# A change to a kernel

A Trainium2 kernel in raw Bass. Each change is traced through the code before it is run; then its result is given, and at the end why.

## The inputs

From the reference program:

~~~python
D_MODEL = 1024
BATCH = 1
SEQ = 256
DEPTH = 1
MEM_LEN = 256
HEAD_DIM = 64
MIX_WIDTH = D_MODEL
DA_WIDTH = MIX_WIDTH // 2
SB_WIDTH = MIX_WIDTH - DA_WIDTH
DA_HEADS = DA_WIDTH // (2 * HEAD_DIM)
DA_V = 2 * HEAD_DIM
SB_HEADS = SB_WIDTH // HEAD_DIM
DA_Q_COLS = DA_HEADS * 2 * HEAD_DIM
DA_K_COLS = DA_HEADS * 2 * HEAD_DIM
DA_V_COLS = DA_HEADS * DA_V
SB_COLS = SB_HEADS * HEAD_DIM
IN_COLS = DA_Q_COLS + DA_K_COLS + DA_V_COLS + 3 * SB_COLS
ROT_DIM = HEAD_DIM // 4
ROPE_THETA = 500000.0
X_HEADS = 4
X_HEAD_DIM = D_MODEL // X_HEADS
D_FF = 4 * D_MODEL
Q_BLOCK = 128
EPS = 1e-6
ROPE_THETA_2 = 10000.0
NORM_EPS = 1e-6
NEG = -1e30
NSA_HEADS = 12
NSA_KV_GROUPS = 3
NSA_HPG = NSA_HEADS // NSA_KV_GROUPS
CMP_BLOCK = 32
CMP_STRIDE = 16
CMP_HIDDEN = 256
SLC_BLOCK = 64
SLC_TOPK = 16
WIN_SIZE = 512
SLC_Q_BLOCK = 64
WIN_Q_BLOCK = 128
DIL_PAIRS = ((128, 1), (512, 4), (2048, 16))
DIL_GROUPS = len(DIL_PAIRS)
DIL_HPG = 4
DIL_HEADS = DIL_GROUPS * DIL_HPG
def setup_inputs(seed=0):
    out = dict(first_inputs(seed))
    for name, value in second_inputs(seed + 1).items():
        if name != "x":
            out[name + "_2"] = value
    return out
def setup_inputs(seed=0):
    import zlib
    import numpy as np
    out = dict(_drawn_inputs(seed))
    spreads = {}
    factors = {'lambda_k1': 3.127,
     'lambda_q2': 3.306,
     'g_subln': 4.834,
     'g_cross': 8.0,
     'g_mem': 8.0,
     'g_mlp': 3.211,
     'norm1_g_2': 7.557,
     'q_norm_a_2': 8.0,
     'k_norm_cmp_2': 8.0,
     'k_norm_slc_2': 8.0,
     'k_norm_win_2': 8.0,
     'cmp_k_pos_2': 5.913,
     'q_norm_b_2': 8.0,
     'k_norm_b_2': 8.0,
     'norm2_g_2': 8.825,
     'cmp_v_pos_2': 6.064}
    for name, (base, spread) in spreads.items():
        noise = np.random.default_rng([zlib.crc32(name.encode()), seed]).standard_normal(out[name].shape)
        drawn = base * np.exp(spread * noise) if base else spread * noise
        out[name] = __import__('jax').numpy.asarray(drawn.astype(out[name].dtype))
    for name, factor in factors.items():
        out[name] = (out[name] * factor).astype(out[name].dtype)
    return out
~~~

## The kernel

This version passes the check below. Parts that the changes do not touch are left out, as marked.

~~~python
import math
from contextlib import ExitStack
import numpy as np
import concourse.bass as bass
from concourse import mybir
D = 1024
S = 256
P = 128
NT = S // P
KT = D // P
HD = 64
EPS = 1e-6
# ... lines 13 to 20 left out
C_ID, C_TRI, C_ONE = 0, 128, 256
# ... lines 22 to 25 left out
C_SMALL = 644
C_CAUS, C_STR, C_DIL = 644, 772, 900
C_ALL = C_DIL + 3 * 384
# ... lines 29 to 56 left out
def build(nc, a, out):
# ... lines 58 to 60 left out
    with ctx:
        def sb(name, shape, dt=f32):
            return ctx.enter_context(nc.sbuf_tensor(name, shape, dt))
        def sem(name):
            return ctx.enter_context(nc.semaphore(name))
        RAW = [sb(f"raw{i}", [P, 2048]) for i in range(3)]
        HI = [sb(f"w_hi{i}", [P, 4096], f32r) for i in range(2)]
        LO = [sb(f"w_lo{i}", [P, 4096], f32r) for i in range(2)]
        XH = [sb(f"x_hi{i}", [P, 2048], f32r) for i in range(2)]
        XL = [sb(f"x_lo{i}", [P, 2048], f32r) for i in range(2)]
        xn = sb("xn", [P, NT, D])
        h = sb("h", [P, NT, D])
        gbuf = [sb(f"gain{i}", [P, D]) for i in range(2)]
        cst = sb("cst", [P, C_SMALL])
        mbf = sb("mbf", [P, P + C_ALL - C_SMALL], bf16)
        AR = sb("arena", [P, 16712])
        ST = sb("small", [P, 1710])
# ... lines 78 to 80 left out
        def small(n):
            st_at[0] += n
            assert st_at[0] <= 1710, st_at[0]
            return ST[:, st_at[0] - n:st_at[0]]
        def bank(b, n=1):
            return PS[:, 512 * b:512 * (b + n)]
        ident = cst[:, C_ID:C_ID + P]
        tri = cst[:, C_TRI:C_TRI + P]
        negones = cst[:, C_ONE:C_ONE + P]
        identb = mbf[:, 0:P]
        def maskb(col, n):
            return mbf[:, P + col - C_SMALL:P + col - C_SMALL + n]
        u_qa, u_ka, u_va, u_vs = (AR[:, 1024 * i:1024 * i + 1024].rearrange("p (t c) -> p t c", t=NT)
                                  for i in range(4))
        qaT, kaT, qsT, ksT = (AR[:, 4096 + 1024 * i:5120 + 1024 * i] for i in range(4))
# ... lines 96 to 101 stand in the diff
        comb1 = AR[:, 15872:16384]
        sq1 = AR[:, 12288:13312]
        qxT = AR[:, 0:2048]
        u2 = AR[:, 0:2 * GM].rearrange("p (t c) -> p t c", t=NT)
        qT = AR[:, 8520:10056]
        kT = AR[:, 10056:11592]
        qbT = AR[:, 11592:13128]
        kbT = AR[:, 13128:14664]
        kdup = [AR[:, 11592:12360], AR[:, 12360:13128]]
        cdup = AR[:, 13128:14664]
        kc2 = AR[:, 11592:13128]
        AT = AR[:, 13128:14568]
# ... lines 114 to 122 left out
        sqb = xn[:, :, :].rearrange("p t c -> p (t c)")[:, 0:1536]
        eps = small(1)
        marks = small(40)
        ss_n, y0_n, nr_n = small(14), small(14), small(14)
        t_nr1, t_nr2 = small(48), small(48)
        rstd_n = small(14)
        r45 = small(2)
        rB, diag = AR[:, 15688:15944], AR[:, 15944:16200]
        den, nmx = small(160), small(160)
        coef = small(4)
        lamv = AR[:, 14848:15104]
        lamp = AR[:, 15104:15232]
# ... lines 135 to 140 stand in the diff
        ang = small(32)
        rn = small(32)
        scs = small(32)
        rp = AR[:, 14336:14848]
        gq = small(6 * 64)
        T1, T2 = gbuf[1][:, 256:384], gbuf[1][:, 384:512]
        ss_h, y0_h, rs_h = small(24), small(24), small(24)
        pe2 = small(32)
        vecs = small(128)
        w2sb = sb("w2sb", [P, 2, 2, 64])
        sgn = small(72)
        smax = small(24)
# ... lines 153 to 162 left out
        scb = gbuf[1][:, 512:872]
        raw_loaded = [sem(f"raw_loaded{i}") for i in range(3)]
        x_loaded, mem_loaded, cst_loaded = sem("x_loaded"), sem("mem_loaded"), sem("cst_loaded")
        msk_loaded, misc_loaded = sem("msk_loaded"), sem("misc_loaded")
        gain_loaded = [sem(f"gain_loaded{i}") for i in range(7)]
        out_stored = sem("out_stored")
# ... lines 169 to 174 stand in the diff
        evac_done = sem("evac_done")
        tb_done = sem("tb_done")
        tb_hi = sem("tb_hi")
        tb_evac = sem("tb_evac")
        xn_ready = sem("xn_ready")
        norm_sq = sem("norm_sq")
        norm_used = sem("norm_used")
        src_ready = sem("src_ready")
        masks_ready = sem("masks_ready")
        rope_arg = sem("rope_arg")
# ... lines 185 to 212 left out
        rb_done, rb_taken = sem("rb_done"), sem("rb_taken")
# ... lines 214 to 217 left out
        strips, halves = [], []
# ... lines 219 to 223 left out
        def row_strip(parts, x, k0, first=False, last=False, mode="acc"):
# ... lines 225 to 250 left out
        MLP1 = len(strips)
# ... lines 252 to 362 left out
        def den_of(n):
            u = units[n]
            if u["kind"] == "dil":
# ... lines 366 to 369 left out
        def z_bank(j):
            return bank(4 + 2 * (j % 2), 2).rearrange("p (h x) -> p h x", h=2)[:, :, 0:384]
        def wide(x):
            return x.rearrange("p (h x) -> p h x", h=2)
        def scores_of(n):
# ... lines 375 to 381 stand in the diff
            v = v if len(v.shape) == 1 else v[0]
            return v.partition_broadcast(P)
        def raw_wait(eng, n):
            eng.wait_ge(raw_loaded[n % 3], 16 * (n // 3 + 1))
# ... lines 386 to 394 stand in the diff
            misc.append((gsub, a["g_subln"][0].partition_broadcast(P)))
            for n, name in enumerate(("q_norm_a_2", "k_norm_slc_2", "k_norm_win_2", "q_norm_b_2",
# ... lines 397 to 402 left out
            misc.insert(0, (posi[:, :], a["positions"][0].rearrange("(t p) -> p t", p=P)))
            gains_at = {18: 2, 26: 3, 36: 4, 38: 5, half_of[IN2 + 13][0]: 6}
# ... lines 405 to 411 stand in the diff
                if n in gains_at:
                    g = gains_at[n]
                    sp.wait_ge(norm_used, g - 1)
                    if g == 6:
                        sp.wait_ge(gates_in, 2)
                    sp.dma_start(gbuf[g % 2][:, :], gain_src(g)).then_inc(gain_loaded[g], 16)
                if n >= 3:
                    if n - 3 < 2:
                        sp.wait_ge(lo_first, n - 2)
                    if n - 3 == 0:
                        sp.wait_ge(lo_done, 1)
                    elif n - 3 == 1:
                        pass
                    elif n - 3 == RAW_W1:
                        sp.wait_ge(raw_used, 1)
# ... lines 427 to 438 stand in the diff
            for b in range(4):
                t, c = b // 2, slice(512 * (b % 2), 512 * (b % 2) + 512)
                sp.wait_ge(res_done, b + 1)
                sp.dma_start(out[0, P * t:P * t + P, c], h[:, t, c]).then_inc(out_stored, 16)
            sp.wait_ge(out_stored, 64)
        @block.gpsimd
        def _(pool):
            for s in range(NS):
# ... lines 447 to 459 left out
                for q, n in enumerate(half_of[s]):
# ... lines 461 to 463 left out
                    for i, (c0, c1) in enumerate(parts):
                        pool.wait_ge(hi_done, 3 * s + 2 * q + i + 1)
                        for d0 in range(c0, c1, 512):
                            d1 = min(d0 + 512, c1)
                            x = nc.gpsimd.tensor_tensor(LO[s % 2][:, 2048 * q + d0:2048 * q + d1], RAW[n % 3][:, d0:d1],
                                                        HI[s % 2][:, 2048 * q + d0:2048 * q + d1].bitcast(f32),
                                                        ALU.subtract)
                        if i == len(parts) - 1:
                            x.then_inc(lo_done, 1)
        @block.scalar
        def _(act):
            chain = [0]
            def link(ins):
                chain[0] += 1
# ... lines 478 to 485 stand in the diff
                                              accum_out=ss_n[:, 2 * i + t:2 * i + t + 1]))
                c = slice(2 * i, 2 * i + 2)
                link(nc.scalar.activation(nr_n[:, c], ss_n[:, c], ACT.Ln, scale=1.0 / D, bias=eps))
                nc.scalar.activation(y0_n[:, c], nr_n[:, c], ACT.Exp, scale=-0.5).then_inc(norm_sq, 1)
            strip_n = [0]
            def hi(s, part=None):
                assert s == strip_n[0]
                strip_n[0] += part != 0
                if s >= 2 and part != 1:
                    act.wait_ge(strip_done, s - 1)
                for q, n in enumerate(half_of[s]):
                    if part is not None and q != part:
                        continue
                    raw_wait(act, n)
                    for c0, c1 in pieces(q, halves[n][1]):
                        nc.scalar.activation(HI[s % 2][:, 2048 * q + c0:2048 * q + c1], RAW[n % 3][:, c0:c1],
                                             ACT.Copy).then_inc(hi_done, 1)
            tb = [0]
            fill = [0]
            def fill_hi():
                buf, done = FILLS[fill[0]]
                act.wait_ge(strip_done, done)
                for b in range(4):
                    t, kh = b // 2, b % 2
                    act.wait_ge(tb_done, tb[0] + 1)
                    dst = XH[buf][:, 1024 * kh:1024 * kh + 1024].rearrange("p (k u) -> p k u", u=S)
                    src = bank(4 + tb[0] % 4).rearrange("p (k u) -> p k u", u=P)
                    nc.scalar.activation(dst[:, :, P * t:P * t + P], src, ACT.Copy).then_inc(tb_hi, 1)
                    tb[0] += 1
                fill[0] += 1
            def exps(n):
# ... lines 517 to 523 left out
                for i in range(last + 1):
                    c = slice(u["w"] * i, u["w"] * i + u["w"])
                    x = nc.scalar.activation(u["pr"][n % 2][:, c], sc[:, i // per, i % per, :], ACT.Exp,
                                             bias=nm[:, i // per, i % per:i % per + 1],
                                             accum_out=dn[:, i // per, i % per:i % per + 1])
                    if i == last:
# ... lines 530 to 544 stand in the diff
            nc.scalar.activation(scs, ang, ACT.Sin).then_inc(rope_sin, 1)
# ... lines 546 to 552 stand in the diff
            hi(7)
            for n in range(U_X):
                exps(n)
                if n >= 4:
                    hi(8, n - 4)
            for half in range(2):
                if half == 0:
                    hi(9, 0)
                js = (2 * half, 2 * half + 1)
# ... lines 562 to 570 left out
                if half == 0:
                    act.wait_ge(sub_sq, 1)
                    link(nc.scalar.activation(y0_s, ss_s, ACT.Ln, scale=1.0 / P, bias=eps))
                    nc.scalar.activation(y0_s, y0_s, ACT.Exp, scale=-0.5).then_inc(sub_y0, 1)
# ... lines 575 to 597 left out
            def mlp(base, a0, abuf, before):
                for i in range(2, 16):
                    hi(base + i)
                    for j in range(8):
                        if up_strip(0, j) == i - 2:
                            act.wait_ge(sq_ready, a0 + j + 1)
                            act.wait_ge(strip_done, down_strip(base, j - 2) + 1 if j >= 2 else before)
                            c = slice(1024 * (j % 2), 1024 * (j % 2) + 1024)
                            nc.scalar.activation(XH[abuf][:, c], act_q, ACT.Copy).then_inc(a_hi, 1)
# ... lines 607 to 615 left out
            def head_stats(i, col, heads):
# ... lines 617 to 623 left out
                nc.scalar.activation(y0_h[:, 0:m], y0_h[:, 0:m], ACT.Exp, scale=-0.5).then_inc(hn_y0, 1)
            hi(IN2 + 3)
            act.wait_ge(evac_done, strips[IN2 + 1]["evac"])
# ... lines 627 to 629 left out
            act.wait_ge(evac_done, strips[IN2 + 3]["evac"])
# ... lines 631 to 634 left out
            nc.scalar.activation(sgn, sgn, ACT.Exp, scale=-1.0).then_inc(sg_exp, 1)
# ... lines 636 to 640 left out
            nc.scalar.activation(y0_h[0:15, 0:3], y0_h[0:15, 0:3], ACT.Exp, scale=-0.5).then_inc(kc_y0, 1)
            act.wait_ge(evac_done, strips[IN2 + 5]["evac"])
            head_stats(3, QB, 12)
            hi(IN2 + 8)
            act.wait_ge(evac_done, strips[IN2 + 6]["evac"])
# ... lines 646 to 679 left out
        def _(dve):
# ... lines 681 to 684 left out
            def link(ins):
                chain[0] += 1
                ins.then_inc(dve_step, 1)
                dve.wait_ge(dve_step, chain[0])
            def signal(sm, n):
                cell = marks[:, marked[0]:marked[0] + 1]
                marked[0] += 1
                assert marked[0] <= marks.shape[1]
                V.tensor_copy(cell, eps).then_inc(sm, n)
            def newton(r, ss, y0, width):
                n = ss.shape[1]
                p = ss.shape[0]
                m, q = t_nr1[0:p, 0:n], t_nr2[0:p, 0:n]
                V.tensor_scalar(m, ss, 1.0 / width, EPS, ALU.mult, ALU.add).then_inc(dve_step, 1)
                chain[0] += 1
                link(V.scalar_tensor_tensor(q, y0, -0.5, y0, ALU.mult, ALU.mult))
                link(V.tensor_tensor(q, q, m, ALU.mult))
                link(V.scalar_tensor_tensor(r, q, 1.5, y0, ALU.add, ALU.mult))
            def bc(ap, shape):
# ... lines 704 to 721 stand in the diff
                for b in range(4):
                    t, kh = b // 2, b % 2
                    dve.wait_ge(tb_hi, 4 * fill[0] + b + 1)
                    c = slice(1024 * kh, 1024 * kh + 1024)
                    dst = XL[buf][:, c].rearrange("p (k u) -> p k u", u=S)[:, :, P * t:P * t + P]
                    sub = XH[buf][:, c].bitcast(f32).rearrange("p (k u) -> p k u", u=S)[:, :, P * t:P * t + P]
                    src = bank(4 + tb[0] % 4).rearrange("p (k u) -> p k u", u=P)
                    V.tensor_tensor(dst, src, sub, ALU.subtract).then_inc(tb_evac, 1)
                    tb[0] += 1
                fill[0] += 1
            def tb_take(fn, last=None):
                dve.wait_ge(tb_done, tb[0] + 1)
# ... lines 734 to 740 stand in the diff
                if d["mode"] == "tok":
                    src = src.rearrange("p (t c) -> p t c", t=NT)[:, :, 0:d["w"]]
                if rows is not None:
                    V.tensor_tensor(dst, src, bc(rows.unsqueeze(2), [P, NT, d["w"]]), ALU.mult).then_inc(evac_done, 1)
                elif rb:
                    V.scalar_tensor_tensor(dst.rearrange("p (c u) -> p c u", u=S),
                                           src.rearrange("p (c u) -> p c u", u=S), scale,
                                           bc(rB.unsqueeze(1), [P, 4, S]), ALU.mult, ALU.mult).then_inc(evac_done, 1)
                elif scale is None:
                    V.tensor_copy(dst, src).then_inc(evac_done, 1)
                else:
                    V.tensor_scalar(dst, src, scale, None, ALU.mult).then_inc(evac_done, 1)
                dve.wait_ge(evac_done, d["evac"])
            def bank_wait(r, b):
                if b < 3:
                    dve.wait_ge(bank_done, 3 * r + b + 1)
                else:
                    dve.wait_ge(strip_done, BANKED[r] + 1)
            def residual(s, gain):
                r = BANKED.index(s)
                for b in range(4):
                    t, c = b // 2, slice(512 * (b % 2), 512 * (b % 2) + 512)
                    bank_wait(r, b)
                    x = V.tensor_tensor(h[:, t, c], h[:, t, c], bank(b), ALU.add)
# ... lines 765 to 768 left out
                    if b == 0 and s in GAIN_OF:
                        dve.wait_ge(gain_loaded[GAIN_OF[s]], 16)
                    V.tensor_tensor(xn[:, t, c], h[:, t, c], gain[:, c], ALU.mult).then_inc(xn_ready, 1)
                if gain is not None:
                    signal(evac_done, 1)
                    signal(src_ready, 1)
# ... lines 775 to 781 stand in the diff
                    x.then_inc(diag_ready, 1)
                bcasts[0] += 1
                dve.wait_ge(rb_done, bcasts[0])
                V.tensor_scalar(rB, dst[:, 0:S], -1.0, None, ALU.mult).then_inc(rb_taken, 1)
# ... lines 786 to 809 stand in the diff
            inv = cst[:, C_INV:C_INV + 8]
            base = rp[:, 0:32].rearrange("p (s t f) -> p s t f", s=2, t=NT)
# ... lines 812 to 822 left out
            V.tensor_scalar(ang, ang, PI_LOW, -PI_LOW, ALU.min, ALU.max).then_inc(rope_arg, 1)
            link(V.tensor_tensor(lamp, lamv[:, 0:128], lamv[:, 128:256], ALU.mult))
            V.tensor_reduce(lams, lamp.rearrange("p (a c) -> p a c", a=2), AX.X, ALU.add).then_inc(lam_arg, 1)
            def rope1(u):
# ... lines 827 to 836 left out
                link(V.tensor_tensor(x1, tmp[0], tmp[1], ALU.subtract))
                V.tensor_tensor(x2, tmp[2], tmp[3], ALU.add).then_inc(qk_ready, 1)
            evac(1, u_ka, rows=rstd_n[:, 0:2])
            dve.wait_ge(rope_sin, 1)
            rope1(u_qa)
            dve.wait_ge(qk_ready, 1)
# ... lines 843 to 854 stand in the diff
                    if i < n1:
                        u = units[i]
                        dve.wait_ge(sc_done, i + 1)
                        V.tensor_reduce(den_of(i)[1], scores_of(i), AX.X, ALU.max, negate=True).then_inc(mx_done, 1)
                    if n0 <= i - 1 < n1:
# ... lines 860 to 862 left out
                        V.tensor_copy(units[i - 1]["pr"][2 + (i - 1) % 2], bank(6)).then_inc(pt_done, 1)
# ... lines 864 to 867 left out
            def post_diff(n, u):
# ... lines 869 to 872 left out
                o = bank(7)[:, 0:P * k].rearrange("p (s c) -> p s c", c=P)
# ... lines 874 to 877 left out
                wv = w.rearrange("p (c h d) -> p h c d", c=2, d=P)
                y = xn[:, u["t"], P * u["hs"][0]:P * u["hs"][0] + P * nh].rearrange("p (h d) -> p h d", d=P)
# ... lines 880 to 889 stand in the diff
            link(V.tensor_scalar(nlam, nlam, -LAM_INIT, None, ALU.add))
            unit_loop(0, U_X, post_diff, hook_diff)
            def sub_norm():
                ya = xn[:, :, 0:512]
# ... lines 894 to 896 left out
                newton(rs_s, ss_s, y0_s, P)
# ... lines 898 to 901 left out
            for half in range(2):
                for j in (2 * half, 2 * half + 1):
                    dve.wait_ge(z_ln, j + 1)
                    V.scalar_tensor_tensor(wide(sbz[j % 2]), z_bank(j), 0.0, wide(sbz[j % 2]),
# ... lines 906 to 912 stand in the diff
            fill_lo()
            residual(11, gbuf[0])
            signal(norm_used, 1)
            fill_lo()
            row_scale(2)
            broadcast_rstd(2, bank(7))
            evac(12, qxT[:, 0:1024], 0.0625, rb=True)
            evac(13, qxT[:, 1024:2048], 0.0625, rb=True)
            def post_cross(n, u):
                k = 2
                link(V.reciprocal(coef[:, 0:k].rearrange("p (r s) -> p r s", r=2), den_of(n)[0]))
                o = bank(7).rearrange("p (s c) -> p s c", c=256)
# ... lines 925 to 935 left out
            def activate(j, done, a0, abuf, i=None):
                def at(count, per_turn):
                    return count if i is None else i * per_turn + count
                dve.wait_ge(strip_done, at(done, 4))
                V.scalar_tensor_tensor(act_q.rearrange("p (c u) -> p c u", u=S),
                                       bank(4 + 2 * (j % 2), 2).rearrange("p (c u) -> p c u", u=S), 0.0,
                                       bc(rB.unsqueeze(1), [P, 4, S]), ALU.max, ALU.mult).then_inc(up_evac, 1)
# ... lines 943 to 948 left out
                V.tensor_tensor(XL[abuf][:, c], act_q, XH[abuf][:, c].bitcast(f32), ALU.subtract).then_inc(a_lo, 1)
                dve.wait_ge(a_lo, at(n, 2))
            def mlp(base, a0, abuf):
                for j in (0, 1):
                    activate(j, up_strip(base, j) + 1, a0, abuf)
                if base == MLP1:
                    dve.wait_ge(gain_loaded[4], 16)
                    dve.wait_ge(gain_loaded[5], 16)
# ... lines 957 to 1021 left out
            for b in range(3):
                dve.wait_ge(tb_done, tb[0] + 1)
                src = bank(4 + tb[0] % 4)
                link(V.tensor_copy(kc2[0:64, 512 * b:512 * b + 512], src[0:64, :]))
                V.tensor_copy(kc2[64:128, 512 * b:512 * b + 512].rearrange("p (g u) -> p g u", u=S)[:, :, 0:S - 1],
                              src[64:128, :].rearrange("p (g u) -> p g u", u=S)[:, :, 1:S]).then_inc(tb_evac, 1)
# ... lines 1028 to 1043 left out
            dve.wait_ge(tb_done, tb[0] + 1)
# ... lines 1045 to 1062 left out
            dve.wait_ge(tb_done, tb[0] + 1)
# ... lines 1064 to 1096 left out
            dve.wait_ge(tb_done, tb[0] + 1)
# ... lines 1098 to 1117 left out
            V.tensor_tensor(s3, s3, bc(smax.unsqueeze(2), [P, 24, CMP_N]), ALU.subtract).then_inc(cs_arg, 1)
# ... lines 1119 to 1132 left out
            for b in range(3):
# ... lines 1134 to 1136 left out
                else:
                    dve.wait_ge(tb_done, tb[0] + 1)
                    src = bank(4 + tb[0] % 4)
                    link(V.tensor_copy(xn[:, t, c:768], src[:, 0:768 - c]))
                    V.tensor_copy(xn[:, t + 1, 0:c + 512 - 768], src[:, 768 - c:512]).then_inc(tb_evac, 1)
# ... lines 1142 to 1163 left out
            def post_dil(n, u):
                k = len(u["segs"])
                c = 512 + 64 * u["hs"][0]
                V.tensor_copy(u2[:, u["t"], c:c + 64 * k].rearrange("p (s r c) -> p r s c", r=2, c=64),
                              bank(7)[:, 0:64 * k].rearrange("p (r s c) -> p r s c", r=2, c=64)).then_inc(post_done, 1)
            gate_cols = [QB, QB + 512, QB + 1024, QA]
            def gate_evac(g):
                s = IN2 + 9 + g
                dve.wait_ge(strip_done, s + 1)
# ... lines 1173 to 1175 left out
                dve.wait_ge(evac_done, strips[s]["evac"])
# ... lines 1177 to 1183 left out
            def dilation_max():
# ... lines 1185 to 1187 left out
                V.tensor_tensor(lse, lse, bc(d8v[0].unsqueeze(2), [P, NT, 3, 4]), ALU.subtract).then_inc(dl_arg, 1)
# ... lines 1189 to 1213 left out
            for b in range(4):
# ... lines 1215 to 1220 left out
                V.tensor_tensor(xn[:, t, c], xn[:, t, c], gb, ALU.add).then_inc(xn_ready, 1)
# ... lines 1222 to 1230 left out
        def _(pe):
            T = nc.tensor
# ... lines 1233 to 1248 left out
            def steps_of(s):
                m = strips[s]["mode"]
                outer = NT if m == "tok" else 4
                inner = 4 if m in ("acc", "down", "mixed") else KT
                return [(o, k) for o in range(outer) for k in range(inner)]
            def strip(s, first=0, last=None, fill_waits={}, i=None):
                def at(count, per_turn):
                    return count if i is None else i * per_turn + count
                steps = steps_of(s)
# ... lines 1258 to 1260 left out
                hi_, lo_ = HI[s % 2], LO[s % 2]
                xh, xl = XH[d["x"]], XL[d["x"]]
                if first == 0:
                    pe.wait_ge(lo_done, at(los(half_of[s][0]), 8))
# ... lines 1265 to 1272 left out
                        pe.wait_ge(a_lo, at(a_n[0], 2))
                b0 = 4 + 2 * (d["j"] % 2) if m == "up" else d.get("pair", 0)
# ... lines 1275 to 1286 stand in the diff
                        x = three(bank(b0 + o)[:, 0:w], xh[:, x0:x0 + P], xl[:, x0:x0 + P],
                                  hi_[:, c:c + w], lo_[:, c:c + w], k == 0, k == KT - 1, False)
                    elif m in ("T", "up"):
                        c = 2048 * (k // 4) + w * (k % 4) + P * o
                        dst = PS[:, 512 * b0 + S * o:512 * b0 + S * o + S]
                        x = three(dst, xh[:, S * k:S * k + S], xl[:, S * k:S * k + S],
                                  hi_[:, c:c + P], lo_[:, c:c + P], k == 0, k == KT - 1, True)
                    else:
                        t, n = o // 2, o % 2
                        c = 1024 * k + 512 * n
                        x0 = S * (d["k0"] + k) + P * t
# ... lines 1298 to 1306 left out
                if last == len(steps):
                    x.then_inc(strip_done, 1)
# ... lines 1309 to 1314 left out
            def fill(k, posts={}):
                for b in range(4):
                    if b in posts:
                        pe.wait_ge(post_done, posts[b])
                    t, kh = b // 2, b % 2
                    pe.wait_ge(xn_ready, 4 * fills[0] + b + 1)
                    dst = tb_bank()
                    for q in range(4):
                        c = P * (4 * kh + q)
                        last = T.transpose(dst[:, P * q:P * q + P], xn[:, t, c:c + P], ident)
                    last.then_inc(tb_done, 1)
                fills[0] += 1
            def broadcast_rstd(dst):
                bcasts[0] += 1
                pe.wait_ge(diag_ready, 2 * bcasts[0])
                T.matmul(dst[:, 0:S], negones, diag, start=True, stop=True).then_inc(rb_done, 1)
            def head_T(src, n_pairs):
                for b in range(n_pairs // 2):
                    dst = tb_bank()
                    for q in range(4):
                        pair, t = 2 * b + q // 2, q % 2
                        last = T.transpose(dst[:, P * q:P * q + P], src(pair, t), ident)
                    last.then_inc(tb_done, 1)
            def unit_loop(n0, n1, hook):
                for i in range(n0, n1 + 2):
                    if i < n1:
# ... lines 1341 to 1350 left out
                        for k in range(per):
                            for r in range(2):
                                qk = u["segs"][per * r + k]["qk"]
                                for x, (q, kk) in enumerate(qk):
                                    first = mask is None and k == 0 and x == 0
                                    last = T.matmul(sc[:, r, k, :], q, kk, start=first, stop=x == len(qk) - 1,
                                                    skip_group_check=True)
# ... lines 1358 to 1381 left out
            def row_strips(s):
                strip(s, fill_waits={0: tb[0] - 3, 8: tb[0] - 1})
                pe.wait_ge(tb_evac, tb[0])
                strip(s + 1)
            def mlp_products(s0, s1):
                strip(s0)
                broadcast_rstd(bank(0))
                strip(s0 + 1)
                pe.wait_ge(rb_taken, bcasts[0])
                strip(s0 + 2)
                with pe.Fori(0, MLP_TURNS) as i:
                    for s in range(s0 + 3, s0 + 7):
                        strip(s, i=i)
# ... lines 1395 to 1409 stand in the diff
            strip(4)
# ... lines 1411 to 1423 stand in the diff
                if j >= 2:
                    pe.wait_ge(z_at, j - 1)
                b = z_bank(j)
                for hh in range(2):
                    T.matmul(b[:, hh, :].rearrange("p (s c) -> p s c", c=P)[:, 0:3:2, :], identb,
                             maskb(C_STR, P).unsqueeze(1).broadcast_to([P, 2, P]), start=True, stop=False,
                             skip_group_check=True)
                for kt in range(2):
                    for hh in range(2):
                        r = slice(64 * hh, 64 * hh + 64)
                        last = T.matmul(b[:, hh, 256 * kt:256 * kt + S - P * kt],
# ... lines 1435 to 1437 left out
            def z_sums(j):
                pe.wait_ge(z_sp, j + 1)
                b, sp = z_bank(j), sbz[j % 2]
                for hh in range(2):
                    T.matmul(b[:, hh, :], tri, sp[:, 384 * hh:384 * hh + 384], start=False, stop=True,
                             skip_group_check=True)
# ... lines 1444 to 1459 left out
            for half in range(2):
# ... lines 1461 to 1466 left out
                pe.wait_ge(evac_done, strips[7]["evac"])
# ... lines 1468 to 1476 left out
            pe.wait_ge(evac_done, strips[13]["evac"])
# ... lines 1478 to 1485 left out
            strip(IN2, fill_waits={0: tb[0] - 2, 8: tb[0]})
# ... lines 1487 to 1490 left out
            T.transpose(dst[:, 0:32], vecs[0:32, :], ident[0:32, 0:32]).then_inc(tb_done, 1)
# ... lines 1492 to 1500 left out
            raw_wait(pe, RAW_W1)
# ... lines 1502 to 1510 left out
            last.then_inc(tb_done, 1)
# ... lines 1512 to 1516 left out
            last.then_inc(tb_done, 1)
# ... lines 1518 to 1527 left out
            last.then_inc(tb_done, 1)
# ... lines 1529 to 1536 left out
            last.then_inc(tb_done, 1)
# ... lines 1538 to 1545 left out
            last.then_inc(tb_done, 1)
            strip(IN2 + 8)
            pe.wait_ge(pc_ready, 1)
            for lo4, hi4 in ((0, 4), (4, 6)):
# ... lines 1550 to 1552 left out
                last.then_inc(tb_done, 1)
# ... lines 1554 to 1556 left out
            for b, dst in enumerate(dsts):
# ... lines 1558 to 1560 left out
                last.then_inc(tb_done, 1)
# ... lines 1562 to 1567 left out
            def hook2(i):
                k = i - U_A
                if k == 0:
                    pe.wait_ge(evac_done, strips[IN2 + 10]["evac"])
# ... lines 1572 to 1581 left out
            fill(9)
            pe.wait_ge(tb_evac, tb[0])
            mlp_products(MLP2, NS)
def _pieces():
# ... lines 1586 to 1589 left out
        p = math.floor(rest / q) * q
        out.append(p)
        rest -= p
# ... lines 1593 to 1599 stand in the diff
        "cmp_k_pos_2", "cmp_k_w1_2", "cmp_k_w2_2", "cmp_v_pos_2", "cmp_v_w1_2", "cmp_v_w2_2",
        "q_norm_b_2", "k_norm_b_2", "w_o_a_2", "w_o_b_2", "w_out_2", "norm2_g_2", "w_up_2", "w_down_2"]
def kernel(**inputs):
    import numpy as _np
    import concourse.bacc as _bacc
    from concourse import mybir as _mybir
    from concourse.bass_utils import run_bass_kernel_spmd as _run
    nc = _bacc.Bacc("TRN2", target_bir_lowering=False, num_devices=1, dynamic_dma_scratch_size=1024)
    arrays, aps = {}, {}
    for name in _INS:
# ... lines 1610 to 1615 stand in the diff
    build(nc, aps, out)
    r = _run(nc, [arrays], core_ids=[0])
    return r.results[0]["out"]
~~~

## The check

Each version is built for the chip and then run in the instruction-level simulator with its race detector on. The run must end, and the outputs must be finite and agree with the reference within bounds. A version can fail by a data race, a semaphore race, a deadlock, NaN or inf, wrong values, a read of memory that it has not written, or a refusal by the build. The simulator fills memory that was never written with NaN and refuses most reads of bytes that still belong to an earlier tile.

## Change 1, to the kernel above

~~~diff
--- before.py
+++ after.py
@@ -96,6 +96,9 @@
         kmT = AR[:, 8192:10240]
         vm = AR[:, 10240:12288].rearrange("p (t c) -> p t c", t=NT)
         memx = vm
+        xT, memT = AR[:, 5120:7168], AR[:, 12288:14336]
+        msk = AR[:, 8192:8192 + C_ALL - C_SMALL]
+        rBm = AR[:, 1536:1792]
         pr1 = [AR[:, 12288 + 512 * i:12800 + 512 * i] for i in range(4)]
         sbz = [AR[:, 0:768], AR[:, 14336:15104]]
         sba = [AR[:, 768:1536], AR[:, 15104:15872]]
@@ -135,6 +138,7 @@
         lams = small(2)
         lame = small(2)
         nlam = small(1)
+        gT = small(2 * KT)
         gsub = small(128)
         ss_s, y0_s, rs_s = small(8), small(8), small(8)
         posf = small(2)
@@ -169,6 +173,9 @@
         hi_done = sem("hi_done")
         lo_done = sem("lo_done")
         lo_first = sem("lo_first")
+        raw_first, gT_loaded, xT_loaded, memT_loaded = (sem("raw_first"), sem("gT_loaded"), sem("xT_loaded"),
+                                                        sem("memT_loaded"))
+        split_hi, split_lo = sem("split_hi"), sem("split_lo")
         w1_loaded = sem("w1_loaded")
         raw_used = sem("raw_used")
         strip_done = sem("strip_done")
@@ -375,7 +382,7 @@
             half = bank(4 - 2 * (n % 2), 2).rearrange("p (r x) -> p r x", r=2)[:, :, 0:256]
             return half.rearrange("p r (s w) -> p r s w", w=units[n]["w"])
         NORMS = ["g_mix", "g_mem", "g_cross", "g_mlp", "g_final", "norm1_g_2", "norm2_g_2"]
-        FILLS = [(0, 0), (1, 0), (0, 6), (1, 10), (0, 12), (1, 14), (1, MLP1 + 14),
+        FILLS = [(0, 6), (1, 10), (0, 12), (1, 14), (1, MLP1 + 14),
                  (0, MLP1 + 16), (1, IN2 + 13), (0, IN2 + 15)]
         def gain_src(g):
             v = a[NORMS[g]]
@@ -386,9 +393,8 @@
         block = ctx.enter_context(nc.Block())
         @block.sync
         def _(sp):
-            sp.dma_start(h[:, :, :], a["x"].rearrange("o (t p) d -> p (o t) d", p=P)).then_inc(x_loaded, 16)
-            sp.dma_start(gbuf[0][:, :], gain_src(0)).then_inc(gain_loaded[0], 16)
-            sp.dma_start(cst[:, :], a["cst"][:, 0:C_SMALL]).then_inc(cst_loaded, 16)
+            sp.dma_start(gT, a["gT"]).then_inc(gT_loaded, 16)
+            sp.dma_start(xT[:, 0:1024], a["xT"][:, 0:1024]).then_inc(xT_loaded, 16)
             misc = []
             for n, name in enumerate(("lambda_q1", "lambda_q2", "lambda_k1", "lambda_k2")):
                 misc.append((lamv[:, 64 * n:64 * n + 64], a[name][0].partition_broadcast(P)))
@@ -405,7 +411,7 @@
             for n, (src, size, s) in enumerate(halves):
                 if n in W1_AT:
                     sp.wait_ge(norm_used, 4)
-                    sp.wait_ge(tb_done, 32)
+                    sp.wait_ge(tb_done, 24)
                     for dst, kv, k0, nk in W1_PARTS[2 * W1_AT.index(n):2 * W1_AT.index(n) + 2]:
                         src1 = a[kv][0].rearrange("(k p) n -> p k n", p=P)[:, k0:k0 + nk, :]
                         sp.dma_start(dst, src1).then_inc(w1_loaded, 16)
@@ -427,12 +433,20 @@
                     else:
                         sp.wait_ge(lo_done, los(n - 3))
                 dst = RAW[n % 3][:, 0:size].rearrange("p (k n) -> p k n", k=src.shape[1])
+                if n == 0:
+                    sp.dma_start(dst[:, 0:2, :], src[:, 0:2, :]).then_inc(raw_first, 16)
+                    sp.dma_start(xT[:, 1024:2048], a["xT"][:, 1024:2048]).then_inc(xT_loaded, 16)
+                    dst, src = dst[:, 2:4, :], src[:, 2:4, :]
                 sp.dma_start(dst, src).then_inc(raw_loaded[n % 3], 16)
+                if n == 2:
+                    sp.dma_start(h[:, :, :], a["x"].rearrange("o (t p) d -> p (o t) d", p=P)).then_inc(x_loaded, 16)
                 if n == 3:
+                    sp.dma_start(cst[:, :], a["cst"][:, 0:C_SMALL]).then_inc(cst_loaded, 16)
+                    sp.dma_start(memT, a["memT"]).then_inc(memT_loaded, 16)
+                if n == 4:
                     sp.dma_start(memx, a["mem"].rearrange("o (t p) d -> p (o t) d", p=P)).then_inc(mem_loaded, 16)
-                    sp.dma_start(gbuf[1][:, :], gain_src(1)).then_inc(gain_loaded[1], 16)
-                if n == 4:
-                    sp.dma_start(AR[:, 0:C_ALL - C_SMALL], a["cst"][:, C_SMALL:C_ALL]).then_inc(msk_loaded, 16)
+                if n == 5:
+                    sp.dma_start(msk, a["cst"][:, C_SMALL:C_ALL]).then_inc(msk_loaded, 16)
                 with nc.allow_non_contiguous_dma(reason="one position per partition"):
                     for small_dst, small_src in misc[6 * (n - 5):6 * (n - 4)] if 5 <= n <= 7 else []:
                         sp.dma_start(small_dst, small_src).then_inc(misc_loaded, 16)
@@ -478,8 +492,6 @@
                 ins.then_inc(act_step, 1)
                 act.wait_ge(act_step, chain[0])
             def norm_stats(i, src):
-                if i == 1:
-                    act.wait_ge(norm_used, i)
                 junk = AR[:, 4096:5120] if i == 0 else sq_junk
                 for t in range(NT):
                     link(nc.scalar.activation(xn[:, t, :] if i == 1 else junk, src[:, t, :], ACT.Square,
@@ -530,15 +542,31 @@
                         x.then_inc(ex_done, 1)
             act.wait_ge(rope_arg, 1)
             nc.scalar.activation(lame[:, 0:1], eps, ACT.Copy)
-            fill_hi()
-            hi(0)
+            def split(buf, src, k0):
+                for k in range(k0, k0 + 4):
+                    c = slice(S * k, S * k + S)
+                    nc.scalar.activation(XH[buf][:, c], src[:, c], ACT.Copy,
+                                         scale=gT[:, KT * buf + k:KT * buf + k + 1]).then_inc(split_hi, 1)
+            act.wait_ge(gT_loaded, 16)
+            act.wait_ge(xT_loaded, 16)
+            split(0, xT, 0)
+            act.wait_ge(raw_first, 16)
+            nc.scalar.activation(HI[0][:, 0:1024], RAW[0][:, 0:1024], ACT.Copy).then_inc(hi_done, 1)
+            act.wait_ge(xT_loaded, 32)
+            split(0, xT, 4)
+            raw_wait(act, 0)
+            nc.scalar.activation(HI[0][:, 1024:2048], RAW[0][:, 1024:2048], ACT.Copy).then_inc(hi_done, 1)
+            raw_wait(act, 1)
+            nc.scalar.activation(HI[0][:, 2048:4096], RAW[1][:, 0:2048], ACT.Copy).then_inc(hi_done, 1)
+            strip_n[0] = 1
             hi(1)
             act.wait_ge(x_loaded, 16)
-            act.wait_ge(rope_arg, 1)
             norm_stats(0, h)
             hi(2)
+            act.wait_ge(memT_loaded, 16)
+            split(1, memT, 0)
+            split(1, memT, 4)
             act.wait_ge(mem_loaded, 16)
-            act.wait_ge(tb_done, 4)
             norm_stats(1, memx)
             hi(3)
             act.wait_ge(rope_arg, 2)
@@ -546,7 +574,6 @@
             act.wait_ge(lam_arg, 1)
             nc.scalar.activation(lame, lams, ACT.Exp).then_inc(lam_exp, 1)
             hi(4)
-            fill_hi()
             tb[0] += 4
             hi(5)
             hi(6)
@@ -704,18 +731,12 @@
                 return ap.broadcast_to(shape)
             tb = [0]
             fill = [0]
-            def norm_apply(i, src, dst, into_xn):
-                dve.wait_ge(norm_sq, i + 1)
-                dve.wait_ge(gain_loaded[i], 16)
-                newton(rstd_n[:, 2 * i:2 * i + 2], ss_n[:, 2 * i:2 * i + 2], y0_n[:, 2 * i:2 * i + 2], D)
-                for t in range(NT):
-                    x = V.scalar_tensor_tensor(dst[:, t, :], src[:, t, :], rstd_n[:, 2 * i + t:2 * i + t + 1],
-                                               gbuf[i % 2][:, :], ALU.mult, ALU.mult)
-                    if into_xn:
-                        x.then_inc(xn_ready, 2)
-                    else:
-                        link(x)
-                signal(norm_used, 1)
+            def split_x(buf, src):
+                for k in range(KT):
+                    c = slice(S * k, S * k + S)
+                    dve.wait_ge(split_hi, KT * buf + k + 1)
+                    V.scalar_tensor_tensor(XL[buf][:, c], src[:, c], gT[:, KT * buf + k:KT * buf + k + 1],
+                                           XH[buf][:, c].bitcast(f32), ALU.mult, ALU.subtract).then_inc(split_lo, 1)
             def fill_lo():
                 buf, done = FILLS[fill[0]]
                 dve.wait_ge(strip_done, done)
@@ -734,7 +755,7 @@
                 fn(bank(4 + tb[0] % 4)).then_inc(tb_evac, 1)
                 tb[0] += 1
                 dve.wait_ge(tb_evac, tb[0])
-            def evac(s, dst, scale=None, rows=None, rb=False):
+            def evac(s, dst, scale=None, rows=None, rb=False, rB=rB):
                 d = strips[s]
                 dve.wait_ge(strip_done, s + 1)
                 src = bank(d["pair"], 2)
@@ -775,7 +796,7 @@
             def row_scale(i):
                 dve.wait_ge(norm_sq, i + 1)
                 newton(rstd_n[:, 2 * i:2 * i + 2], ss_n[:, 2 * i:2 * i + 2], y0_n[:, 2 * i:2 * i + 2], D)
-            def broadcast_rstd(i, dst):
+            def broadcast_rstd(i, dst, rB=rB):
                 for t in range(NT):
                     x = V.tensor_scalar(diag[:, P * t:P * t + P], ident, rstd_n[:, 2 * i + t:2 * i + t + 1], None,
                                         ALU.mult)
@@ -786,24 +807,16 @@
                 dve.wait_ge(rb_taken, bcasts[0])
             V.memset(eps, EPS).then_inc(rope_arg, 1)
             dve.wait_ge(rope_arg, 1)
-            dve.wait_ge(x_loaded, 16)
-            dve.wait_ge(gain_loaded[0], 16)
-            for b in range(4):
-                t, c = b // 2, slice(512 * (b % 2), 512 * (b % 2) + 512)
-                V.tensor_tensor(xn[:, t, c], h[:, t, c], gbuf[0][:, c], ALU.mult).then_inc(xn_ready, 1)
-            signal(norm_used, 1)
-            fill_lo()
+            dve.wait_ge(gT_loaded, 16)
+            dve.wait_ge(xT_loaded, 32)
+            split_x(0, xT)
+            signal(norm_used, 2)
             for n_hi, raw, c0, c1 in ((2, 0, 1024, 2048), (3, 1, 2048, 4096)):
                 dve.wait_ge(hi_done, n_hi)
                 V.tensor_tensor(LO[0][:, c0:c1], RAW[raw][:, c0 - 2048 * raw:c1 - 2048 * raw],
                                 HI[0][:, c0:c1].bitcast(f32), ALU.subtract).then_inc(lo_first, 1)
-            dve.wait_ge(msk_loaded, 16)
-            V.tensor_copy(mbf[:, P:], AR[:, 0:C_ALL - C_SMALL]).then_inc(masks_ready, 1)
-            V.tensor_copy(identb, ident).then_inc(masks_ready, 1)
-            dve.wait_ge(masks_ready, 2)
             row_scale(0)
             evac(0, u_qa, rows=rstd_n[:, 0:2])
-            norm_apply(1, memx, xn, True)
             dve.wait_ge(cst_loaded, 16)
             dve.wait_ge(misc_loaded, 16 * 16)
             link(V.tensor_copy(posf, posi[:, :]))
@@ -843,12 +856,18 @@
             rope1(u_ka)
             evac(2, u_va, rows=rstd_n[:, 0:2])
             broadcast_rstd(0, bank(4))
+            dve.wait_ge(memT_loaded, 16)
+            split_x(1, memT)
             evac(3, qsT, 0.125, rb=True)
-            fill_lo()
             for x, dst, scale in ((0, qaT, 0.125), (1, kaT, 1.0)):
                 for b in range(2):
                     tb_take(lambda src: V.tensor_scalar(dst[:, 512 * b:512 * b + 512], src, scale, None, ALU.mult))
+            dve.wait_ge(msk_loaded, 16)
+            V.tensor_copy(mbf[:, P:], msk).then_inc(masks_ready, 1)
+            V.tensor_copy(identb, ident).then_inc(masks_ready, 1)
             evac(4, ksT, 1.0, rb=True)
+            row_scale(1)
+            broadcast_rstd(1, bank(7), rBm)
             evac(5, u_vs, rows=rstd_n[:, 0:2])
             def unit_loop(n0, n1, post, hook):
                 for i in range(n0, n1 + 2):
@@ -880,10 +899,9 @@
                 link(V.tensor_tensor(y, wv[:, :, 0, :], wv[:, :, 1, :], ALU.add))
             def hook_diff(i):
                 if i == 3:
-                    evac(6, kmT[:, 0:1024])
+                    evac(6, kmT[:, 0:1024], 1.0, rb=True, rB=rBm)
                 if i == 7:
-                    evac(7, kmT[:, 1024:2048])
-            dve.wait_ge(tb_done, 8)
+                    evac(7, kmT[:, 1024:2048], 1.0, rb=True, rB=rBm)
             link(V.tensor_scalar(gsub, gsub, 1.0 - LAM_INIT, None, ALU.mult))
             dve.wait_ge(lam_exp, 1)
             link(V.tensor_tensor(nlam, lame[:, 1:2], lame[:, 0:1], ALU.subtract))
@@ -906,7 +924,7 @@
                                            ALU.max, ALU.add).then_inc(z_sp, 1)
                 if half == 0:
                     sub_norm()
-                evac(8 + half, vm[:, :, 512 * half:512 * half + 512])
+                evac(8 + half, vm[:, :, 512 * half:512 * half + 512], rows=rstd_n[:, 2:4])
             dve.wait_ge(z_pv, 4)
             for t in range(NT):
                 V.tensor_copy(xn[:, t, 512:1024], bank(2 + t)).then_inc(xn_ready, 2)
@@ -1275,12 +1293,8 @@
                 for n_step, (o, k) in enumerate(steps[first:last]):
                     if n_step in fill_waits:
                         pe.wait_ge(tb_evac, fill_waits[n_step])
-                    if s == 0 and first + n_step == 0:
-                        pe.wait_ge(lo_first, 1)
                     if first + n_step == (2 if m in ("acc", "down", "mixed") else 4):
                         pe.wait_ge(lo_done, at(los(half_of[s][1]), 8))
-                        if s == 0:
-                            pe.wait_ge(lo_first, 2)
                     if m == "tok":
                         c = 2048 * (k // 4) + w * (k % 4)
                         x0 = S * k + P * o
@@ -1395,15 +1409,36 @@
                 ups[0] += 2 * (MLP_TURNS - 1)
                 a_n[0] += 2 * (MLP_TURNS - 1)
                 strip(s1 - 1)
-            pe.wait_ge(cst_loaded, 16)
-            fill(0)
-            strip(0, fill_waits={0: tb[0] - 2, 8: tb[0]})
+            def first_strip():
+                d, hi_, lo_, xh, xl = strips[0], HI[0], LO[0], XH[0], XL[0]
+                steps = [(o, k, 512 * k, S * k + P * o) for o, k in steps_of(0)]
+                for o, k, c, x0 in steps:
+                    if o == 0:
+                        pe.wait_ge(split_hi, k + 1)
+                        if k in (0, 2, 4):
+                            pe.wait_ge(hi_done, 1 + k // 2)
+                    T.matmul(bank(d["pair"] + o), xh[:, x0:x0 + P], hi_[:, c:c + 512], start=k == 0, stop=False,
+                             skip_group_check=True)
+                for o, k, c, x0 in steps:
+                    if o == 0:
+                        pe.wait_ge(split_lo, k + 1)
+                    T.matmul(bank(d["pair"] + o), xl[:, x0:x0 + P], hi_[:, c:c + 512], start=False, stop=False,
+                             skip_group_check=True)
+                for o, k, c, x0 in steps:
+                    if o == 0 and k == 0:
+                        pe.wait_ge(lo_done, 1)
+                    if o == 0 and k in (2, 4):
+                        pe.wait_ge(lo_first, k // 2)
+                    last = T.matmul(bank(d["pair"] + o), xh[:, x0:x0 + P], lo_[:, c:c + 512], start=False, stop=k == 7,
+                                    skip_group_check=True)
+                last.then_inc(strip_done, 1)
+            first_strip()
             strip(1)
             strip(2)
             strip(3)
+            pe.wait_ge(cst_loaded, 16)
             broadcast_rstd(bank(4))
             pe.wait_ge(rb_taken, 1)
-            fill(1)
             pe.wait_ge(qk_ready, 2)
             for u in (u_qa, u_ka):
                 head_T(lambda pair, t: u[:, t, P * pair:P * pair + P], 4)
@@ -1411,13 +1446,16 @@
             strip(5)
             pe.wait_ge(masks_ready, 2)
             pe.wait_ge(tb_evac, tb[0])
+            broadcast_rstd(bank(7))
             pe.wait_ge(evac_done, strips[2]["evac"])
+            pe.wait_ge(split_lo, 2 * KT)
             def hook1(i):
                 if i < 3:
                     strip(6, 11 * i, min(32, 11 * i + 11))
                 elif i > 3:
                     strip(7, 8 * (i - 4), 8 * (i - 3))
                 if i == 0:
+                    pe.wait_ge(rb_taken, 2)
                     pe.wait_ge(evac_done, strips[5]["evac"])
             unit_loop(0, U_X, hook1)
             def z_scores(j):
@@ -1593,7 +1631,7 @@
     return out + [float(np.float32(rest))]
 TWO_PI = _pieces()
 PI_LOW = float(np.nextafter(np.float32(math.pi), np.float32(0)))
-TB_Y2 = 58
+TB_Y2 = 50
 _INS = ["x", "mem", "positions", "g_mix", "w_in", "lambda_q1", "lambda_k1", "lambda_q2", "lambda_k2",
         "g_subln", "w_out", "g_cross", "g_mem", "w_xq", "w_xkv", "w_xo", "g_mlp", "w_up", "w_down",
         "g_final", "norm1_g_2", "w_in_2", "q_norm_a_2", "k_norm_cmp_2", "k_norm_slc_2", "k_norm_win_2",
@@ -1610,6 +1648,13 @@
         v = _np.ascontiguousarray(inputs[name])
         arrays[f"in_{name}"] = v
         aps[name] = nc.dram_tensor(f"in_{name}", v.shape, _mybir.dt.from_np(v.dtype), kind="ExternalInput").ap()
+    for name in ("x", "mem"):
+        v = _np.asarray(inputs[name])[0].T.reshape(KT, P, S).transpose(1, 0, 2).reshape(P, KT * S)
+        arrays[f"in_{name}T"] = _np.ascontiguousarray(v)
+        aps[f"{name}T"] = nc.dram_tensor(f"in_{name}T", v.shape, _mybir.dt.float32, kind="ExternalInput").ap()
+    v = _np.concatenate([_np.asarray(inputs[name]).reshape(KT, P).T for name in ("g_mix", "g_mem")], axis=1)
+    arrays["in_gT"] = _np.ascontiguousarray(v)
+    aps["gT"] = nc.dram_tensor("in_gT", v.shape, _mybir.dt.float32, kind="ExternalInput").ap()
     arrays["in_cst"] = constants()
     aps["cst"] = nc.dram_tensor("in_cst", arrays["in_cst"].shape, _mybir.dt.float32, kind="ExternalInput").ap()
     out = nc.dram_tensor("out", (1, S, D), _mybir.dt.float32, kind="ExternalOutput").ap()
~~~

### Trace

1. Hunks in order.
 - Views: xT is AR 5120:7168, memT 12288:14336, msk 8192:9600, rBm 1536:1792.
 - `gT = small(2 * KT)` adds 16 columns to ST.
 - New semaphores: raw_first, gT_loaded, xT_loaded, memT_loaded, split_hi, split_lo.
 - FILLS loses its first two entries.
 - SP: gT and half of xT load first; half 0 of the weights splits in two with the other xT half between; h, cst, memT, mem and msk move to n = 2, 3, 3, 4, 5; the gains 0 and 1 go; the W1 wait falls from 32 to 24.
 - ACT: fill_hi twice replaced by `split`; strip 0's hi written by hand.
 - DVE: norm_apply and fill_lo replaced by `split_x`; evac and broadcast_rstd take an rB; the mask copy moves.
 - PE: strip 0 becomes first_strip; fill(0) and fill(1) go; a second broadcast goes to bank 7.
 - TB_Y2 falls from 58 to 50; the host adds xT, memT and gT.

2. Do transpose counts stay aligned? Two fills of 4 banks leave, so 8 tb_done increments. PE, ACT and DVE each drop 8: `fill_hi()` twice, `fill_lo()` twice, `fill(0)` and `fill(1)`, while ACT keeps `tb[0] += 4` for head_T. The bank rotation `4 + tb[0] % 4` keeps its phase since 8 is a multiple of 4. 32 becomes 24 and 58 becomes 50. xn_ready loses 4 plus 2·2 = 8, and PE's `4 * fills[0] + b + 1` starts from 0 at the later fill. The next fill is (0, 6), the former third entry. Aligned on the printed lines.

3. Strip 0 hi and lo. ACT makes hi_done 1, 2, 3 for HI columns 0:1024, 1024:2048, 2048:4096. PE waits `1 + k // 2` at k = 0, 2, 4, with c = 512k: 0, 1024, 2048. That matches. In the third pass k=0 waits lo_done 1, k=2 lo_first 1, k=4 lo_first 2; DVE writes LO 1024:2048 for the first and 2048:4096 for the second. The final step is o=1, k=7, and it signals strip_done. Each bank's first matmul has k == 0 with start, and the rest accumulate; the two outputs sit in different banks. Pool's parts for s=0 stand in omitted lines, but SP's existing `lo_done, 1` for n−3 = 0 and nothing for 1 agrees with one increment.

4. RAW[0]: the first DMA fills columns 0:1024 and raises raw_first by 16; the second fills 1024:2048 and raises raw_loaded[0] by 16. ACT waits raw_first before 0:1024 and raw_wait 0 before the rest. DVE's and Pool's reads follow hi_done. The refill at n=3 follows lo_first 1 and lo_done 1. Each half has its own semaphore here, so the count has one meaning.

5. The same question for xT. SP issues `sp.dma_start(xT[:, 0:1024], ...).then_inc(xT_loaded, 16)`, then at n=0 the raw_first DMA, then `sp.dma_start(xT[:, 1024:2048], ...).then_inc(xT_loaded, 16)`. What does ACT's `act.wait_ge(xT_loaded, 16)` prove before `split(0, xT, 0)` reads columns 0:1024? Is there an SP wait between the issues? For n=0 `n >= 3` is false, 0 is not among the printed gains_at keys 18, 26, 36, 38, and the misc building issues nothing by itself. half_of[IN2 + 13][0] is a late half, and W1 needs norm_used 4, so neither can hold at n=0. No printed line waits for the first load.

6. So both loads can be in flight on one semaphore. The Trainium skill's DMA page says a DMA's 16 is a sum of per-engine increments, that engines finish independently, and that with two DMAs in flight on one semaphore a threshold can pass while the earlier one has not fully landed. For example, 12 increments from load one plus 4 from load two give 16 with four engines' shares of columns 0:1024 missing. Being on the same SP queue does not help: that page says completion is not FIFO per issuing engine. Does ACT have another line closing it? gT_loaded concerns another buffer, and raw_first is awaited only after split(0, xT, 0). The wait at 32 comes later. The wait at 16 can be met by different increments. By contrast DVE waits for 32, the total of both, which is unambiguous.

7. Among the other shared counters, misc_loaded is awaited at 16·16 and out_stored at 64, each a printed total rather than a partial count. raw_loaded reuse is separated by lo waits, and after RAW_W1 by raw_used. memT, gT, cst, h, mem and msk each use one semaphore for one load. The ambiguity is confined to xT_loaded at 16.

8. Arena reuse. qsT (6144:7168) is written by DVE's evac(3) after split_x(0), which had seen all eight split_hi, so ACT's reads are past too. kaT follows later on DVE. ACT's junk 4096:5120 misses xT. memT lies under pr1, whose exps come after DVE's mx_done, which follows split_x(1) and its waits for ACT's split_hi. rope1's temporaries are in omitted lines. msk is copied before evac(6) overwrites kmT. rBm lies in u_ka, whose transposes are done when the fourth tb_take has passed; sba[0] ends at 1536, so it misses rBm.

9. Second broadcast: DVE raises diag_ready to 4, PE waits 4, raises rb_done to 2, DVE writes rBm and raises rb_taken to 2, and PE's hook waits 2 at i = 0. ident is guarded by cst_loaded on both sides. vm written over memx: norm_sq 2 precedes through row_scale(1). signal(norm_used, 2) at once satisfies the waits of gains 2 and 3, whose buffers are no longer held by gains 0 and 1.

10. Deadlock: raw 3 needs lo_first 1, from DVE after split_x(0), which needs xT 32 and ACT's split; neither needs raw 3. cst and memT at n=3 precede their waiters. No cycle shows. ST: the sum is not formable because small() calls are omitted.

11. Arithmetic: XH takes x·g, XL takes x·g minus it, and 1/rms comes afterwards through rows or rB, for mem through rBm and rows 2:4. The split is consistent. The g_mem columns 8:16 match `KT * buf + k`.

12. Weighing: values and most orders hold. The certain flaw in the program text is the partial wait on xT_loaded with two loads outstanding, met by ACT's first split. The same flaw could be named as a data race on xT, but the cause is the shared count. Forecast: a semaphore race; the remaining doubt is the omitted lines and how finely in-flight increments are modelled.

Verdict before the run: it fails with a semaphore race (chance of passing: 17 in 100).

### Result

The version failed with a semaphore race.

~~~text
SemaphoreRace: Activation (I-1091) waits for semaphore $121 xT_loaded >= 16, which can be met by SP (I-53) (incremented it to 16) and also by SP (I-55) (incremented it to 32): on hardware the wait may pass after either.
~~~

## Trying a fix

Steps 5 and 6 found it: `xT_loaded >= 16` on Activation can be met by either SP load, I-53 or I-55. Each load needs its own semaphore, since waiting for 32 before the first split would give up the early start on half of xT. DVE must then await both.

~~~diff
--- before.py
+++ after.py
@@ -177,4 +177,5 @@
                                                         sem("memT_loaded"))
         split_hi, split_lo = sem("split_hi"), sem("split_lo")
+        xT_rest = sem("xT_rest")
         w1_loaded = sem("w1_loaded")
         raw_used = sem("raw_used")
@@ -436,5 +437,5 @@
                 if n == 0:
                     sp.dma_start(dst[:, 0:2, :], src[:, 0:2, :]).then_inc(raw_first, 16)
-                    sp.dma_start(xT[:, 1024:2048], a["xT"][:, 1024:2048]).then_inc(xT_loaded, 16)
+                    sp.dma_start(xT[:, 1024:2048], a["xT"][:, 1024:2048]).then_inc(xT_rest, 16)
                     dst, src = dst[:, 2:4, :], src[:, 2:4, :]
                 sp.dma_start(dst, src).then_inc(raw_loaded[n % 3], 16)
@@ -553,5 +554,5 @@
             act.wait_ge(raw_first, 16)
             nc.scalar.activation(HI[0][:, 0:1024], RAW[0][:, 0:1024], ACT.Copy).then_inc(hi_done, 1)
-            act.wait_ge(xT_loaded, 32)
+            act.wait_ge(xT_rest, 16)
             split(0, xT, 4)
             raw_wait(act, 0)
@@ -809,5 +810,6 @@
             dve.wait_ge(rope_arg, 1)
             dve.wait_ge(gT_loaded, 16)
-            dve.wait_ge(xT_loaded, 32)
+            dve.wait_ge(xT_loaded, 16)
+            dve.wait_ge(xT_rest, 16)
             split_x(0, xT)
             signal(norm_used, 2)
~~~

Each xT semaphore now receives one DMA's 16, so a wait for 16 names one load, and DVE still sees both halves before `split_x(0, xT)`. No wait loses its source and no order between engines changes. One more semaphore is allocated; the number $121 suggests room below 256. The doubt is a second fault hidden by the first, most likely in arena reuse or bank use by left-out lines, such as the temporaries of `rope1` against memT. Chance of passing: 73 in 100.

The patched version passed the check.

The run confirms that with one semaphore per xT load the check passes; the patched version was not run on a chip. The patch cures the fault and does not only quiet the check. It costs one more semaphore and keeps the early start on the first half. The forecast's doubt about left-out lines was a guess, and the run showed no second fault.

## Why change 1 failed

The deciding rule is in the Trainium skill's DMA page: a load's 16 is a sum of increments from engines that finish independently, so a second load in flight can fill the count. Before the change, `x_loaded`, `gain_loaded[0]` and `cst_loaded` each counted one load.

On a chip the values could be wrong: ACT could split stale columns of `xT` into `XH`. The page reports stale reads measured on trn2 for this sharing; this kernel on a chip is not run.

The trace in hindsight. Steps 5 and 6 decided it, and they hold: no wait between the two issues, then a partial wait on a count that two loads raise. The example of 12 plus 4 increments is sound. The result settles that the check does not take the two in-flight increments as ordered, though not how finely it counts each of them. Step 7 calls 16·16 for `misc_loaded` "a printed total", but part of the `misc` list is left out, so that clause rested on unseen lines. Step 3's Pool count and step 8's rope1 temporaries rested on left-out lines too, and the trace marked those lines as omitted; step 10 left the ST sum open for the same reason. The patched version keeps those places, which closes them for the check only.

To carry over. When two DMAs increment one semaphore, as after one load is split so that compute can start on the first part, look at each wait below the full total. It names the first load only if the second load's increment is ordered after that wait, or after the first load's increments. With neither order, the wait does not show which load landed: supply one of these orders, give each load its own semaphore, or wait for the full total.
